# A change to a kernel

A Trainium2 kernel in raw Bass. Each change is traced through the code before it is run; then its result is given, and at the end why.

## The inputs

From the reference program:

~~~python
D_MODEL = 1024
BATCH = 1
SEQ = 512
DEPTH = 2
HEAD_DIM = 64
Q_BLOCK = 128
NORM_EPS = 1e-6
NEG_INF = -1e30
FORCE_SCORE = 1e4
DIFF_HEADS = D_MODEL // (2 * HEAD_DIM)
DIFF_QK_DIM = HEAD_DIM // 2
DIFF_V_DIM = HEAD_DIM
NSA_HEADS = D_MODEL // (2 * HEAD_DIM)
NSA_KV_GROUPS = 2
NSA_HEADS_PER_GROUP = NSA_HEADS // NSA_KV_GROUPS
NSA_CMP_BLOCK = 32
NSA_CMP_STRIDE = 16
NSA_SEL_BLOCK = 64
NSA_TOP_N = 16
NSA_WINDOW = 512
NSA_BRANCHES = 3
DIFF_QK_COLS = DIFF_HEADS * 2 * DIFF_QK_DIM
DIFF_V_COLS = DIFF_HEADS * DIFF_V_DIM
NSA_Q_COLS = NSA_HEADS * HEAD_DIM
NSA_KV_COLS = NSA_BRANCHES * 2 * NSA_KV_GROUPS * HEAD_DIM
NSA_GATE_COLS = NSA_BRANCHES * NSA_HEADS
IN_COLS = 2 * DIFF_QK_COLS + DIFF_V_COLS + NSA_Q_COLS + NSA_KV_COLS + NSA_GATE_COLS
ATTN_OUT = DIFF_V_COLS + NSA_Q_COLS
RWKV_HEAD = 64
RWKV_HEADS = D_MODEL // RWKV_HEAD
RWKV_DECAY_LORA = 64
RWKV_ICLR_LORA = 64
RWKV_GATE_LORA = 160
RWKV_LNX_EPS = 64e-5
N_GROUPS = 4
EXPERTS_PER_GROUP = 8
~~~

The reference program's inputs, by name, type and shape:

~~~text
x: float32 [1, 512, 1024]
mix_norm: float32 [2, 1024]
attn_w_in: float32 [1, 1024, 2840]
attn_gate_bias: float32 [1, 24]
diff_q_norm: float32 [1, 32]
diff_k_norm: float32 [1, 32]
diff_lambda: float32 [1, 4, 32]
diff_subln: float32 [1, 64]
nsa_q_norm: float32 [1, 64]
nsa_k_norm: float32 [1, 3, 64]
nsa_cmp_pe: float32 [1, 2, 32, 64]
nsa_cmp_w1: float32 [1, 2, 2048, 64]
nsa_cmp_w2: float32 [1, 2, 64, 64]
attn_w_out: float32 [1, 1024, 1024]
rwkv_mix: float32 [1, 6, 1024]
rwkv_w_r: float32 [1, 1024, 1024]
rwkv_w_k: float32 [1, 1024, 1024]
rwkv_w_v: float32 [1, 1024, 1024]
rwkv_decay_w0: float32 [1, 1024]
rwkv_decay_w1: float32 [1, 1024, 64]
rwkv_decay_w2: float32 [1, 64, 1024]
rwkv_iclr_a0: float32 [1, 1024]
rwkv_iclr_a1: float32 [1, 1024, 64]
rwkv_iclr_a2: float32 [1, 64, 1024]
rwkv_gate_g1: float32 [1, 1024, 160]
rwkv_gate_g2: float32 [1, 160, 1024]
rwkv_k_k: float32 [1, 1024]
rwkv_k_a: float32 [1, 1024]
rwkv_r_k: float32 [1, 1024]
rwkv_ln_w: float32 [1, 1024]
rwkv_ln_b: float32 [1, 1024]
rwkv_w_o: float32 [1, 1024, 1024]
ffn_norm: float32 [2, 1024]
router_group_w: float32 [2, 1024, 4]
router_group_b: float32 [2, 4]
router_expert_w: float32 [2, 1024, 32]
router_expert_b: float32 [2, 32]
expert_w_gate: float32 [2, 32, 1024, 256]
expert_w_up: float32 [2, 32, 1024, 256]
expert_w_down: float32 [2, 32, 256, 1024]
~~~

## The kernel

This version passes the check below. Parts that the changes do not touch are left out, as marked.

~~~python
import numpy as np
from contextlib import ExitStack, contextmanager
import concourse.bass as bass
from concourse import mybir
FP32 = mybir.dt.float32
BF16 = mybir.dt.bfloat16
I32 = mybir.dt.int32
U32 = mybir.dt.uint32
ALU = mybir.AluOpType
ACT = mybir.ActivationFunctionType
AX = mybir.AxisListType
P = 128
S = 512
D = 1024
TT = S // P
KT = D // P
EPS = 1e-6
BIG = 1e30
DQ0, DK0, DV0, NQ0, KV0, GT0, IN_COLS = 0, 512, 1024, 1536, 2048, 2816, 2840
IN_CHUNK = IN_COLS // 8
NCMP = 31
LAMBDA_INIT = 0.8 - 0.6
NE, NG, EPG, DE = 32, 4, 8, 256
CAP = 96
ROUNDS = -(-S // CAP)
LORA_G = 160
HEADS = 16
CH = 64
DECAY = float(np.exp(-0.5))
V_MIX0, V_MIX1, V_MU, V_W0, V_A0, V_KK, V_KA, V_RK, V_LNW, V_LNB = 0, 8, 16, 64, 72, 80, 88, 96, 104, 112
V_DQ, V_DK, V_NQ, V_NK0, V_NK1, V_NK2, V_SUB, V_ROWS = 120, 121, 122, 123, 124, 125, 126, 127
class Link:
    def __init__(self, eng, sem, base=0):
        self.eng, self.sem, self.base, self.n = eng, sem, base, 0
    def __call__(self, ins):
        self.n += 1
        ins.then_inc(self.sem, 1)
        self.eng.wait_ge(self.sem, self.base + self.n)
# ... lines 39 to 45 left out
def const_table():
# ... lines 47 to 72 left out
    selt = (2 * np.arange(KT)[None, :, None] + f // CH == np.arange(P)[:, None, None])
    parts["selt"] = selt.reshape(P, -1)
    where, at = {}, 0
    for name, a in parts.items():
# ... lines 77 to 82 stand in the diff
        singles = []
        for at, name, index in ((V_MIX0, "mix_norm", 0), (V_MIX1, "mix_norm", 1)):
            singles.append((rows[at:at + 8, :], ins[name][index].rearrange("(k p) -> k p", p=P)))
        singles.append((rows[V_MU:V_MU + 48, :], ins["rwkv_mix"][0].rearrange("j (k p) -> (j k) p", p=P)))
# ... lines 87 to 89 left out
        for at, src, n in ((V_DQ, ins["diff_q_norm"], 32), (V_DK, ins["diff_k_norm"], 32),
# ... lines 91 to 96 left out
        def _(sp):
            sp.dma_start(g.const[:], ins["const"]).then_inc(g.sig["const_in"], 16)
            for dst, src in singles[::2]:
                sp.dma_start(dst, src).then_inc(g.sig["vec_in"], 16)
        @block.scalar
        def _(act):
            act.dma_start(g.x[:], ins["x"][0].rearrange("(t p) d -> p t d", p=P)).then_inc(g.x_in, 16)
            for dst, src in singles[1::2]:
                act.dma_start(dst, src).then_inc(g.sig["vec_in"], 16)
            act.wait_ge(g.sig["vec_t"], 1)
            nc.scalar.activation(g.vec[:], g.ps[:, 0, 0:V_ROWS], ACT.Copy).then_inc(g.sig["vec_ready"], 1)
        @block.vector
        def _(dve):
            dve.wait_ge(g.sig["const_in"], 16)
            nc.vector.tensor_copy(g.identb[:], f("ident")).then_inc(g.sig["const_b"], 1)
            nc.vector.tensor_copy(g.negb[:], f("neg")).then_inc(g.sig["const_b"], 1)
            nc.vector.tensor_copy(g.cnegb[:], f("cneg")).then_inc(g.sig["const_b"], 1)
        @block.tensor
        def _(pe):
            pe.wait_ge(g.sig["const_in"], 16)
            pe.wait_ge(g.sig["vec_in"], 16 * len(singles))
            nc.tensor.transpose(g.ps[:, 0, 0:V_ROWS], rows[0:V_ROWS, :], f("ident")[0:V_ROWS, 0:V_ROWS]).then_inc(g.sig["vec_t"], 1)
def normalise(nc, g, xs, x_t, gains, strided, store=(), ready=None, besides=None):
    n = g.norms
    g.norms += 1
    with nc.sbuf_tensor(f"nsq{n}", [P, 2, D], FP32) as sq, nc.sbuf_tensor(f"nst{n}", [P, 3, TT], FP32) as st, \
# ... lines 123 to 126 left out
        def _(act):
            if n == 0:
                act.wait_ge(g.x_in, 16)
            for t in (0, 2):
                if t == 2:
                    act.wait_ge(g.n_sum[0], 2 * n + 1)
                nc.scalar.activation(sq[:, 0, :], g.x[:, t, :], ACT.Square,
                                     accum_out=st[:, 0, t:t + 1]).then_inc(g.n_sum[0], 1)
            act.wait_ge(g.n_ms, n + 1)
            nc.scalar.activation(st[:, 2, :], st[:, 1, :], ACT.Sqrt).then_inc(g.n_rms, 1)
            if store:
                act.wait_ge(g.n_xs, TT * (n + 1))
            for k in range(0, KT, 2):
# ... lines 140 to 142 left out
                nc.scalar.activation(x_t[:, k, :], g.ps[:, k, :], ACT.Copy,
                                     scale=gains[:, k:k + 1]).then_inc(g.n_ev, 1)
            for dst in store:
                act.dma_start(dst.rearrange("(t p) d -> p t d", p=P), xs[:]).then_inc(g.sig["xs_out"], 16)
        @block.vector
        def _(dve):
            if n == 0:
                dve.wait_ge(g.x_in, 16)
            for t in (1, 3):
                if t == 3:
                    dve.wait_ge(g.n_sum[1], 2 * n + 1)
                nc.vector.scalar_tensor_tensor(sq[:, 1, :], g.x[:, t, :], 1.0, g.x[:, t, :], ALU.mult, ALU.mult,
                                               accum_out=st[:, 0, t:t + 1]).then_inc(g.n_sum[1], 1)
            for both in range(2):
                dve.wait_ge(g.n_sum[both], 2 * n + 2)
            nc.vector.tensor_scalar(st[:, 1, :], st[:, 0, :], 1.0 / D, EPS, ALU.mult, ALU.add).then_inc(g.n_ms, 1)
            dve.wait_ge(g.n_rms, n + 1)
            nc.vector.reciprocal(st[:, 0, :], st[:, 2, :]).then_inc(g.n_rs, 1)
            dve.wait_ge(g.n_rs, n + 1)
            for t in range(TT):
                nc.vector.tensor_scalar(xs[:, t, :], g.x[:, t, :], st[:, 0, t:t + 1], None, ALU.mult).then_inc(g.n_xs, 1)
# ... lines 164 to 169 left out
        def _(pe):
            for t in range(TT):
                pe.wait_ge(g.n_xs, TT * n + t + 1)
                for k in range(KT):
                    src = xs[:, t, k:D:KT] if strided else xs[:, t, k * P:(k + 1) * P]
                    last = nc.tensor.transpose(g.ps[:, k, t * P:(t + 1) * P], src, g.view("ident"))
                    if t == TT - 1:
                        last.then_inc(g.n_tr, 1)
def load_in(sp, g, w, wt, b, c):
    sp.dma_start(wt[:, b], w.rearrange("(k p) (c n) -> c p k n", p=P, n=IN_CHUNK)[c]).then_inc(g.sig["win_in"][b], 16)
# ... lines 180 to 182 left out
        def _(sp):
            with sp.Fori(1, 4) as i:
                for b in range(2):
                    sp.wait_ge(g.sig["win_done"][b], 4 * i)
                    load_in(sp, g, w, wt, b, 2 * i + b)
        @block.tensor
        def _(pe):
            with pe.Fori(0, 4) as i:
                for b in range(2):
                    pe.wait_ge(g.sig["win_in"][b], 16 * i + 16)
                    for t in range(TT):
                        pe.wait_ge(g.sig["win_free"][b], i * 4 + t + 1)
                        for k in range(KT):
                            last = nc.tensor.matmul(g.ps[:, 4 * b + t, 0:IN_CHUNK], x_t[:, k, t * P:(t + 1) * P],
                                                    wt[:, b, k, :], start=(k == 0), stop=(k == KT - 1))
                        last.then_inc(g.sig["win_done"][b], 1)
# ... lines 199 to 204 left out
        def _(act):
            for _ in range(4):
                nc.scalar.nop().then_inc(g.sig["win_free"][0], 1)
            copies(act, lambda o, i: nc.scalar.activation(o, i, ACT.Copy), 0)
        @block.vector
        def _(dve):
            for _ in range(4):
                nc.vector.nop().then_inc(g.sig["win_free"][1], 1)
            copies(dve, nc.vector.tensor_copy, 1)
def head_norms(nc, g, h, ins, kt_sel, kt_win, kc_t, vc, rs, gates, lamv, qg, w_out):
    f = g.view
    with ExitStack() as mem:
        def sb(name, shape, dt=FP32):
            return mem.enter_context(nc.sbuf_tensor(name, shape, dt))
        sq = sb("hn_sq", [P, 2, 2304])
        ss = sb("hn_ss", [P, TT, 52])
        rms = sb("hn_rms", [P, TT, 52])
# ... lines 222 to 232 left out
        hid = sb("hn_hid", [P, 2, NCMP])
# ... lines 234 to 240 left out
        block = mem.enter_context(nc.Block())
        @block.sync
        def _(sp):
            sp.dma_start(gb[:], ins["attn_gate_bias"][0].partition_broadcast(P)).then_inc(g.sig["hn_small"], 16)
            sp.dma_start(lp[:], ins["diff_lambda"][0].partition_broadcast(P)).then_inc(g.sig["hn_small"], 16)
            for grp in range(2):
                sp.dma_start(pe_rows[:, 64 * grp:64 * grp + 64], pe_src).then_inc(g.sig["hn_pe"], 16)
                sp.dma_start(w2[64 * grp:64 * grp + 64], w2_src).then_inc(g.sig["hn_w"], 16)
                for v in range(2):
                    sp.dma_start(w1[64 * grp:64 * grp + 64, v], w1_src[v]).then_inc(g.sig["hn_w"], 16)
            load_out(sp, g, ins["attn_w_out"][0], w_out)
        @block.scalar
        def _(act):
            for t in range(TT):
                if t >= 2:
                    act.wait_ge(g.sig["hn_sum"], 2 * t - 2)
                nc.scalar.activation(sq[:, t % 2, 0:1024], h[:, t, 0:1024], ACT.Square).then_inc(g.sig["hn_sq"], 1)
                nc.scalar.activation(sq[:, t % 2, 1024:2304], h[:, t, NQ0:GT0], ACT.Square).then_inc(g.sig["hn_sq"], 1)
# ... lines 259 to 341 left out
        def _(pe):
# ... lines 343 to 351 left out
            for grp in range(2):
                q = slice(64 * grp, 64 * grp + 64)
                for v in range(2):
                    for l in range(32):
                        src = blk[q, v, 0, 0:NCMP, l] if l < 16 else blk[q, v, 1, 1:NCMP + 1, l - 16]
# ... lines 357 to 374 left out
def attention(nc, g, tag, sems, h, ocat, rs, qg, units, n_maps, kt_of, v_of, coef_of, stage, store):
# ... lines 376 to 382 left out
    with ExitStack() as mem:
        def sb(name, shape, dt=FP32):
            return mem.enter_context(nc.sbuf_tensor(tag + name, shape, dt))
# ... lines 386 to 395 left out
        block = mem.enter_context(nc.Block())
# ... lines 397 to 412 left out
        def _(pe):
            with pe.Fori(0, 4) as i:
# ... lines 415 to 433 left out
                def turn(u):
# ... lines 435 to 534 left out
def diff_attention(nc, g, h, ocat, rs, qg, lamv):
# ... lines 536 to 540 left out
    with ExitStack() as mem:
        def sb(name, shape, dt=FP32):
            return mem.enter_context(nc.sbuf_tensor("da_" + name, shape, dt))
# ... lines 544 to 550 left out
        block = mem.enter_context(nc.Block())
# ... lines 552 to 562 left out
        def _(pe):
            with pe.Fori(0, 4) as i:
# ... lines 565 to 578 left out
                def turn(p):
# ... lines 580 to 607 left out
        def _(act):
            with act.Fori(0, 4) as i:
                act.wait_ge(qt_t, i * 2 + 1)
                nc.scalar.activation(q_t[:], g.ps[:, 0, :], ACT.Copy, scale=qg[:, 0:1]).then_inc(kq_ev, 1)
                act.wait_ge(qt_t, i * 2 + 2)
                nc.scalar.activation(k_t[:], g.ps[:, 1, :], ACT.Copy, scale=g.vec[:, V_DK:V_DK + 1]).then_inc(kq_ev, 1)
# ... lines 614 to 628 left out
        def _(dve):
# ... lines 630 to 637 left out
            with dve.Fori(0, 4) as i:
# ... lines 639 to 650 left out
                def store(qt):
                    dve.wait_ge(pv, i * PAIRS + 2 * (qt + 1))
                    link(nc.vector.reciprocal(rec[:, 2 * qt:2 * qt + 2], sums[:, 4 * qt:4 * qt + 4:2]))
                    nc.vector.tensor_tensor(ocat[:, qt, bass.ds(i * P, P)].rearrange("p (m d) -> p m d", d=64),
                                            g.ps[:, 6 + qt % 2, 0:P].rearrange("p (m d) -> p m d", d=64),
                                            rec[:, 2 * qt:2 * qt + 2].unsqueeze(2).to_broadcast([P, 2, 64]), ALU.mult).then_inc(o_free, 1)
# ... lines 657 to 671 left out
def nsa_attention(nc, g, h, ocat, rs, qg, gates, kt_sel, kt_win, kc_t, vc):
# ... lines 673 to 689 left out
    def store_ops(i, qt, tmp):
        out = ocat[:, qt, 512:1024].rearrange("p (g j d) -> p g j d", g=2, j=4)[:, :, bass.ds(i, 1), :].squeeze(2)
        br = tmp[:].rearrange("p (g b) d -> p g b d", g=2)
        yield lambda: nc.vector.tensor_tensor(br[:, :, 0], br[:, :, 0], br[:, :, 1], ALU.add)
        yield lambda: nc.vector.tensor_tensor(out, br[:, :, 0], br[:, :, 2], ALU.add)
    attention(nc, g, "na_", g.na, h, ocat, rs, qg[:, 1:2], units, 6, dict(cmp=kc_t, sel=kt_sel, win=kt_win),
              value, coef, dict(ops=stage_ops, links=0), dict(ops=store_ops, links=5, n_cmp=8))
def load_out(sp, g, w, wt):
    w_v = w.rearrange("(k p) (c n) -> c p k n", p=P, n=S)
    for c in range(2):
        sp.dma_start(wt[:, c], w_v[c]).then_inc(g.sig["po_in"][c], 16)
def project_out(nc, g, wt, src, src_t, scales):
    f = g.view
    with nc.Block() as block:
        @block.tensor
        def _(pe):
            if src is not None:
                for k in range(KT):
                    for t in range(TT):
                        last = nc.tensor.transpose(g.ps[:, k, t * P:(t + 1) * P], src[:, t, k * P:(k + 1) * P], f("ident"))
                    last.then_inc(g.sig["po_tr"], 1)
                pe.wait_ge(g.sig["po_ev"][0], KT // 2)
                pe.wait_ge(g.sig["po_ev"][1], KT // 2)
            for c in range(2):
                pe.wait_ge(g.sig["po_in"][c], 16)
                for t in range(TT):
                    for k in range(KT):
                        last = nc.tensor.matmul(g.ps[:, TT * c + t, :], src_t[:, k, t * P:(t + 1) * P], wt[:, c, k, :],
                                                start=(k == 0), stop=(k == KT - 1))
                    last.then_inc(g.sig["po_mm"], 1)
        @block.scalar
        def _(act):
            if src is not None:
                for k in range(0, KT, 2):
                    act.wait_ge(g.sig["po_tr"], k + 1)
                    nc.scalar.activation(src_t[:, k], g.ps[:, k, :], ACT.Copy, scale=scales[k]).then_inc(g.sig["po_ev"][0], 1)
        @block.vector
        def _(dve):
            if src is not None:
                for k in range(1, KT, 2):
                    dve.wait_ge(g.sig["po_tr"], k + 1)
                    nc.vector.tensor_scalar(src_t[:, k], g.ps[:, k, :], scales[k], None, ALU.mult).then_inc(g.sig["po_ev"][1], 1)
            for c in range(2):
                for t in range(TT):
                    dve.wait_ge(g.sig["po_mm"], TT * c + t + 1)
                    xv = g.x[:, t, c * S:(c + 1) * S]
                    nc.vector.tensor_tensor(xv, g.ps[:, TT * c + t, :], xv, ALU.add).then_inc(g.sig["po_done"], 1)
def sub_norm(nc, g, ocat):
    with nc.sbuf_tensor("sn_sq", [P, TT, 512], FP32) as sq, nc.sbuf_tensor("sn_st", [P, 2, TT, 8], FP32) as st, \
            nc.sbuf_tensor("sn_rms", [P, TT, 8], FP32) as rms, nc.Block() as block:
        @block.scalar
        def _(act):
            nc.scalar.activation(sq[:], ocat[:, :, 0:512], ACT.Square).then_inc(g.sig["sn_sq"], 1)
            act.wait_ge(g.sig["sn_ms"], 1)
            nc.scalar.activation(rms[:], st[:, 1], ACT.Sqrt).then_inc(g.sig["sn_rms"], 1)
            nc.scalar.activation(g.subg[:, 0:1], g.vec[:, V_SUB:V_SUB + 1], ACT.Copy, scale=1.0 - LAMBDA_INIT).then_inc(g.sig["sn_rms"], 1)
        @block.vector
        def _(dve):
            link = Link(dve, g.sig["sn_link"])
            link(nc.vector.memset(g.subg[:, 1:2], 1.0))
            dve.wait_ge(g.sig["sn_sq"], 1)
            link(nc.vector.tensor_reduce(st[:, 0], sq[:].rearrange("p t (s d) -> p t s d", d=64), AX.X, ALU.add))
            nc.vector.tensor_scalar(st[:, 1], st[:, 0], 1.0 / 64, EPS, ALU.mult, ALU.add).then_inc(g.sig["sn_ms"], 1)
            dve.wait_ge(g.sig["sn_rms"], 1)
            link(nc.vector.reciprocal(st[:, 0], rms[:]))
            for t in range(TT):
                o = ocat[:, t, 0:512].rearrange("p (s d) -> p s d", d=64)
                link(nc.vector.tensor_tensor(o, o, st[:, 0, t].unsqueeze(2).to_broadcast([P, 8, 64]), ALU.mult))
def moe(nc, g, L, ins, out=None):
    f = g.view
    pairs = 2 * S
    xs_dram, y_dram, table = g.xs_dram[L], g.y_dram[L], g.table[L]
    with ExitStack() as mem:
        def sb(name, shape, dt=FP32):
            return mem.enter_context(nc.sbuf_tensor(f"m{L}_{name}", shape, dt))
        wg = [sb(f"wg{b}", [P, KT, DE]) for b in range(4)]
        wu = [sb(f"wu{b}", [P, KT, DE]) for b in range(4)]
        wd = [sb(f"wd{b}", [P, 2, D]) for b in range(4)]
# ... lines 768 to 778 left out
        with ExitStack() as routing:
# ... lines 780 to 783 left out
            def first_weights(block):
                @block.sync
                def _(sp):
                    sp.dma_start(gain[:], ins["ffn_norm"][L].rearrange("(p k) -> p k", k=KT)).then_inc(g.sig["gain_in"], 16)
                    sp.dma_start(wr[:, :, 0:NG], ins["router_group_w"][L].rearrange("(p k) e -> p k e", k=KT)).then_inc(g.sig["r_in"], 16)
                    sp.dma_start(wr[:, :, NG:], ins["router_expert_w"][L].rearrange("(p k) e -> p k e", k=KT)).then_inc(g.sig["r_in"], 16)
                    sp.dma_start(br[:, 0:NG], ins["router_group_b"][L].partition_broadcast(P)).then_inc(g.sig["r_in"], 16)
                    sp.dma_start(br[:, NG:], ins["router_expert_b"][L].partition_broadcast(P)).then_inc(g.sig["r_in"], 16)
                    sp.wait_ge(g.sig["r_fill"], 1)
                    sp.dma_start(table.rearrange("(p n) a -> p (n a)", p=P), fill[:]).then_inc(g.sig["r_empty"], 16)
                    for b in range(4):
                        load_expert(sp, b, b, g.sig["w_in"])
                @block.gpsimd
                def _(pool):
                    nc.gpsimd.memset(fill[:], 2 * S).then_inc(g.sig["r_fill"], 1)
            xs, x_t = rb("xs", [P, TT, D]), rb("xt", [P, KT, S])
# ... lines 800 to 812 stand in the diff
        act_g = [sb(f"ag{b}", [P, 2, CAP]) for b in range(2)]
        hid = [sb(f"hid{b}", [P, 2, CAP]) for b in range(2)]
        ysb = [sb(f"ysb{b}", [CAP, D]) for b in range(4)]
        m = dict(wg=wg, wu=wu, wd=wd, gain=gain, xg=xg, ids_g=ids_g, ids_s=ids_s, xg_t=xg_t, act_g=act_g, hid=hid,
                            ysb=ysb, xs_dram=xs_dram, y_dram=y_dram, table=table, load_expert=load_expert, idx_all=idx_all)
# ... lines 818 to 820 left out
def route(nc, g, L, wr, br, x_t, gate, n_max, table):
    f = g.view
    with ExitStack() as mem:
        def sb(name, shape, dt=FP32):
            return mem.enter_context(nc.sbuf_tensor(f"r{L}_{name}", shape, dt))
# ... lines 826 to 833 left out
        st = sb("st", [P, 12, TT])
# ... lines 835 to 839 left out
        block = mem.enter_context(nc.Block())
        @block.tensor
        def _(pe):
            pe.wait_ge(g.sig["r_in"], 64)
# ... lines 844 to 847 left out
            last.then_inc(g.sig["r_lg"], 1)
            pe.wait_ge(g.sig["r_both"], 1)
# ... lines 850 to 855 left out
            last.then_inc(g.sig["r_rank"], 1)
        @block.scalar
        def _(act):
            act.wait_ge(g.sig["r_sub"], 1)
            nc.scalar.activation(eg[:], eg[:], ACT.Exp).then_inc(g.sig["r_exp"], 1)
            act.wait_ge(g.sig["r_sub"], 2)
            nc.scalar.activation(st[:, 5], st[:, 4], ACT.Exp).then_inc(g.sig["r_exp"], 1)
        @block.vector
        def _(dve):
# ... lines 865 to 867 left out
            def first_max(src, n, iota, far, c_, onehot, m):
# ... lines 869 to 871 left out
                link(nc.vector.tensor_reduce(st[:, 11], c_, AX.X, ALU.min))
                link(nc.vector.tensor_tensor(onehot, c_, col(st[:, 11], n), ALU.is_equal))
            dve.wait_ge(g.sig["r_in"], 64)
            dve.wait_ge(g.sig["r_lg"], 1)
            link(nc.vector.tensor_tensor(lg[:], g.ps[:, 0, 0:256].rearrange("p (t e) -> p t e", e=64)[:, :, 0:NG + NE],
                                         br[:].unsqueeze(1).to_broadcast([P, TT, NG + NE]), ALU.add))
            first_max(lg[:, :, 0:NG], NG, "iota4", 8.0, cand4[:], one_g[:], st[:, 0])
            nc.vector.tensor_tensor(eg[:], lg[:, :, 0:NG], col(st[:, 0], NG), ALU.subtract).then_inc(g.sig["r_sub"], 1)
# ... lines 880 to 888 stand in the diff
            first_max(ml[:], NE, "iota32", 64.0, cand[:], pick[1][:], st[:, 3])
            nc.vector.tensor_tensor(both[:], pick[0][:], pick[1][:], ALU.add).then_inc(g.sig["r_both"], 1)
            nc.vector.tensor_tensor(st[:, 4], st[:, 3], st[:, 2], ALU.subtract).then_inc(g.sig["r_sub"], 1)
            dve.wait_ge(g.sig["r_exp"], 2)
            link(nc.vector.tensor_reduce(st[:, 6], eg[:], AX.X, ALU.add))
            link(nc.vector.tensor_scalar(st[:, 7], st[:, 5], 1.0, None, ALU.add))
            link(nc.vector.tensor_tensor(st[:, 8], st[:, 6], st[:, 7], ALU.mult))
            link(nc.vector.reciprocal(gate[:, 0], st[:, 8]))
            link(nc.vector.tensor_tensor(gate[:, 1], gate[:, 0], st[:, 5], ALU.mult))
            dve.wait_ge(g.sig["r_rank"], 1)
# ... lines 899 to 907 left out
            nc.vector.tensor_copy(slot_i[:], slot[:]).then_inc(g.sig["r_slot"], 1)
        @block.gpsimd
        def _(pool):
            pool.wait_ge(g.sig["r_empty"], 16)
            pool.wait_ge(g.sig["r_slot"], 1)
            for c in range(2):
                for t in range(TT):
                    pool.indirect_dma_start(out=table, out_offset=bass.IndirectOffsetOnAxis(ap=slot_i[:, c, t:t + 1], axis=0),
                                            in_=pair_i[:, c, t:t + 1], in_offset=None).then_inc(g.r_tab, 16)
            pool.wait_ge(g.r_tab, 16 * 8)
def experts(nc, g, L, n_max, m):
    f = g.view
    wg, wu, wd, gain, xg, ids_g, ids_s, xg_t = m["wg"], m["wu"], m["wd"], m["gain"], m["xg"], m["ids_g"], m["ids_s"], m["xg_t"]
    act_g, hid, ysb, xs_dram, y_dram, table, load_expert, idx_all = (
        m["act_g"], m["hid"], m["ysb"], m["xs_dram"], m["y_dram"], m["table"], m["load_expert"], m["idx_all"])
    more = n_max is not None
# ... lines 924 to 936 left out
    with nc.Block() as block:
        @block.sync
        def _(sp):
            def run(i, e4):
                for b in range(4):
                    sp.wait_ge(s["down"][b], i + (0 if not more else 1))
# ... lines 943 to 951 left out
        def _(pool):
            held = Held(pool, s["held"])
# ... lines 954 to 960 left out
            def ready(i, e4, b, first, last):
# ... lines 962 to 964 left out
                if not last:
                    pool.wait_ge(s["turn"], 8 * i + 2 * b + 2)
# ... lines 967 to 980 left out
            def one_round(r):
# ... lines 982 to 990 left out
                    gather(base, 0, b)
                one_pass(base, 0, first=True)
                with pool.Fori(1, PASSES - 1) as e4:
                    one_pass(e4 + base, e4)
# ... lines 995 to 1004 stand in the diff
            def turn(i, b):
                pe.wait_ge(s["rows"][b], 16 * i + 16)
                if b >= 2:
                    pe.wait_ge(s["up"], 4 * i + b - 1)
                    pe.wait_ge(s["xt"][b % 2], 4 * i + 2)
                for k in range(KT):
                    last = nc.tensor.transpose(g.ps[:, 2 * (b % 2) + k // 4, (k % 4) * CAP:(k % 4 + 1) * CAP],
                                               xg[b][:, k:D:KT], f("ident")[0:CAP, 0:CAP])
                    if k % 4 == 3:
                        last.then_inc(s["turn"], 1)
            def up(i, b):
                pe.wait_ge(s["w"][b], 48 * i + 48)
                pe.wait_ge(s["xt"][b % 2], 4 * i + 2 * (b // 2) + 2)
                if b >= 2:
                    pe.wait_ge(s["hid"], 4 * i + b - 1)
# ... lines 1020 to 1025 left out
                last.then_inc(s["up"], 1)
            def down(i, b):
                pe.wait_ge(s["hid"], 4 * i + b + 1)
# ... lines 1029 to 1048 left out
        def xt_out(eng, i, b, half):
            eng.wait_ge(s["turn"], 8 * i + 2 * b + half + 1)
            if b >= 2:
                eng.wait_ge(s["up"], 4 * i + b - 1)
# ... lines 1053 to 1057 left out
        def _(act):
            def silu(i, b):
                act.wait_ge(s["up"], 4 * i + b + 1)
                if b >= 2:
                    act.wait_ge(s["hid"], 4 * i + b - 1)
                nc.scalar.activation(act_g[b % 2][:], g.ps[:, 4 + b % 2, 0:2 * CAP].rearrange("p (j n) -> p j n", j=2),
                                     ACT.Silu).then_inc(s["silu"], 1)
            def y_out(i, b):
                act.wait_ge(s["y_free"][b], i + 1)
                act.wait_ge(s["half"], 4 * i + b + 1)
                nc.scalar.activation(ysb[b][:, 0:S], g.ps[0:CAP, 6, :], ACT.Copy).then_inc(s["y"][b], 1)
                act.wait_ge(s["down"][b], i + (2 if more else 1))
                nc.scalar.activation(ysb[b][:, S:D], g.ps[0:CAP, 7, :], ACT.Copy).then_inc(s["y"][b], 1)
# ... lines 1071 to 1078 left out
        def _(dve):
            def mix(i, b):
                dve.wait_ge(s["silu"], 4 * i + b + 1)
                if b >= 2:
                    dve.wait_ge(s["half"], 4 * i + b - 1)
                    dve.wait_ge(s["down"][b - 2], i + (2 if more else 1))
                nc.vector.tensor_tensor(hid[b % 2][:], act_g[b % 2][:],
                                        g.ps[:, 4 + b % 2, 2 * CAP:4 * CAP].rearrange("p (j n) -> p j n", j=2),
                                        ALU.mult).then_inc(s["hid"], 1)
# ... lines 1088 to 1098 left out
def combine(nc, g, L, gate, y_dram, out):
    with nc.sbuf_tensor(f"c{L}_y", [P, 2, TT, D], FP32) as y, nc.Block() as block:
        @block.sync
        def _(sp):
            src = y_dram.rearrange("(c t p) d -> p c t d", p=P, c=2)
            for t in range(TT):
                for c in range(2):
                    sp.dma_start(y[:, c, t], src[:, c, t]).then_inc(g.sig["y_in"][t], 16)
            if out is not None:
                dst = out[0].rearrange("(t p) d -> p t d", p=P)
                for t in range(TT):
                    sp.wait_ge(g.sig["y_add"], 2 * t + 2)
                    sp.dma_start(dst[:, t], g.x[:, t]).then_inc(g.sig["out_done"], 16)
                sp.wait_ge(g.sig["out_done"], 16 * TT)
        @block.vector
        def _(dve):
            for t in range(TT):
                dve.wait_ge(g.sig["y_in"][t], 32)
                for c in range(2):
                    nc.vector.scalar_tensor_tensor(g.x[:, t], y[:, c, t], gate[:, c, t:t + 1], g.x[:, t], ALU.mult,
                                                   ALU.add).then_inc(g.sig["y_add"], 1)
                    dve.wait_ge(g.sig["y_add"], 2 * t + c + 1)
def rwkv_layer(nc, g, ins):
    with signals(nc, "rw_", RWKV_SIGNALS, RWKV_GROUPS) as g.sig, ExitStack() as mem:
        def sb(name, shape, dt=FP32):
            return mem.enter_context(nc.sbuf_tensor("rw_" + name, shape, dt))
# ... lines 1125 to 1128 left out
        with ExitStack() as proj:
# ... lines 1130 to 1138 left out
                def _(sp):
                    rwkv_load(sp, g, ins, w)
            x_t = pb("xt", [P, KT, S])
            with nc.sbuf_tensor("rw_xs", [P, TT, D], FP32) as xs:
# ... lines 1143 to 1151 left out
BIG_NAMES = {0: "rwkv_w_r", 3: "rwkv_w_v", 2: "rwkv_w_k"}
def load_chunk(sp, g, ins, w, n):
    j, c = BIG_CHUNKS[n]
    src = ins[BIG_NAMES[j]][0].rearrange("(k p) (c n) -> c p k n", p=P, n=256)[c]
    sp.dma_start(w.big[:, n % 2], src).then_inc(g.sig["wt_in"][n % 2], 16)
# ... lines 1157 to 1166 left out
def rwkv_project(nc, g, ins, a, x_t, x0, w):
    ORDER = [1, 4, 5, 0, 3, 2]
    xj = [x0, a.kk]
    f = g.view
    with ExitStack() as mem:
        def sb(name, shape, dt=FP32):
            return mem.enter_context(nc.sbuf_tensor("rp_" + name, shape, dt))
        wt, w1, w2, g2 = w.big, w.w1, w.w2, w.g2
        omm = sb("omm", [P, 48])
        hid = {1: sb("hw", [64, S]), 4: sb("ha", [64, S])}
        hg = [sb("hga", [P, S]), sb("hgb", [LORA_G - P, S])]
        stage = sb("st", [P, 2, S])
        block = mem.enter_context(nc.Block())
# ... lines 1180 to 1186 left out
        def _(sp):
            for n in range(2, len(chunks)):
                last = at["p", chunks[n - 2][0], 2 * chunks[n - 2][1] + 1]
                sp.wait_ge(g.sig["pj_mm"], last + 1)
                load_chunk(sp, g, ins, w, n)
        @block.tensor
        def _(pe):
            pe.wait_ge(g.sig["lo_in"], 16 * 7)
            for n, (kind, j, k) in enumerate(outs):
# ... lines 1196 to 1198 left out
                if kind == "h":
                    src = xj[ORDER.index(j) % 2]
# ... lines 1201 to 1211 left out
                else:
                    src = xj[ORDER.index(j) % 2]
# ... lines 1214 to 1280 left out
def rwkv_keys(nc, g, a, tmp, tmp2):
    f = g.view
    with ExitStack() as mem:
        def sb(name, shape, dt=FP32):
            return mem.enter_context(nc.sbuf_tensor("rk_" + name, shape, dt))
        omka = sb("omka", [P, KT])
        norm = sb("norm", [HEADS, 3, S])
        bon = sb("bon", [P, 2, S])
        block = mem.enter_context(nc.Block())
# ... lines 1290 to 1312 left out
        def _(pool):
            pool.wait_ge(g.sig["k_om"], 1)
            pool.wait_ge(g.sig["k_raw"], KT)
            for k in range(KT):
                pool.wait_ge(g.sig["k_sqmm"], 1)
                nc.gpsimd.tensor_scalar(tmp[:, k], a.b[:, k], g.vec[:, V_KA + k:V_KA + k + 1], omka[:, k:k + 1],
                                        ALU.mult, ALU.add).then_inc(g.sig["k_new"], 1)
                pool.wait_ge(g.sig["k_new"], 2 * k + 1)
                nc.gpsimd.tensor_tensor(a.k[:, k], a.k[:, k], tmp[:, k], ALU.mult).then_inc(g.sig["k_new"], 1)
        @block.scalar
        def _(act):
            for k in range(KT):
                act.wait_ge(g.sig["k_raw"], k + 1)
                nc.scalar.activation(tmp[:, k], a.kk[:, k], ACT.Square).then_inc(g.sig["k_sq"], 1)
            act.wait_ge(g.sig["k_sqmm"], 1)
            nc.scalar.activation(norm[:, 0], g.ps[0:HEADS, 0, :], ACT.Sqrt).then_inc(g.sig["k_norm"], 1)
# ... lines 1329 to 1347 left out
        def _(sp):
            for k in range(KT):
                sp.wait_ge(g.sig["k_bv"], k + 1)
                sp.dma_start(g.bonus_dram[k], bon[:, k % 2]).then_inc(g.sig["bon_out"][k % 2], 16)
            sp.wait_ge(g.sig["bon_out"][0], 64)
            sp.wait_ge(g.sig["bon_out"][1], 64)
# ... lines 1354 to 1362 left out
def rwkv_chunks(nc, g, a):
# ... lines 1364 to 1367 left out
    with ExitStack() as mem:
        def sb(name, shape, dt=FP32):
            return mem.enter_context(nc.sbuf_tensor("rc_" + name, shape, dt))
# ... lines 1371 to 1375 left out
        state = sb("S", [P, KT, CH])
# ... lines 1377 to 1380 left out
        block = mem.enter_context(nc.Block())
# ... lines 1382 to 1398 left out
        def after(eng, i, step, half=1):
# ... lines 1400 to 1403 left out
        def _(pe):
            pe.wait_ge(g.sig["c_state"], 1)
            held = Held(pe, g.sig["c_held"])
# ... lines 1407 to 1520 left out
        def _(act):
            def copy(i, step, dst):
                turned = step in ("Bt", "Kt", "Vt")
                for half in range(2):
                    act.wait_ge(g.sig["c_mm"], 2 * (i * N + STEP_AT[step]) + half + 1)
                    src = (g.ps[:, first_bank(step, half), :].rearrange("p (k c) -> p k c", c=CH) if turned
# ... lines 1527 to 1539 left out
            with act.Fori(0, 4) as i:
# ... lines 1541 to 1545 left out
                for c in range(2):
# ... lines 1547 to 1553 left out
                    for half in range(2):
                        act.wait_ge(g.sig["c_tw"], 2 * t + half + 1)
                        nc.scalar.activation(part(U, half)[rows(c)], u_banks(half)[rows(c)], ACT.Copy).then_inc(g.sig["c_uc"], 1)
# ... lines 1557 to 1582 left out
        def _(dve):
# ... lines 1584 to 1596 left out
            with dve.Fori(0, 4) as i:
# ... lines 1598 to 1602 left out
                def masked(step, dst, mask):
                    for half in range(2):
                        dve.wait_ge(g.sig["c_mm"], 2 * (i * N + STEP_AT[step]) + half + 1)
                        nc.vector.tensor_tensor(part(dst, half), two_banks(step, half),
                                                f(mask).unsqueeze(1).unsqueeze(1).to_broadcast([P, 2, 4, CH]), ALU.mult).then_inc(g.sig["c_dve"], 1)
# ... lines 1608 to 1646 left out
def rwkv_finish(nc, g, a, w, w_o):
    f = g.view
    with ExitStack() as mem:
        def sb(name, shape, dt=FP32):
            return mem.enter_context(nc.sbuf_tensor("rf_" + name, shape, dt))
        sq = sb("sq", [P, 2, S])
        norm = sb("norm", [HEADS, 3, S])
        block = mem.enter_context(nc.Block())
        y, gate, bonus = a.r, a.k, a.v
        @block.sync
        def _(sp):
            sp.dma_start(gate[:], g.gate_dram.rearrange("k p s -> p k s")).then_inc(g.sig["f_gate"], 16)
            sp.dma_start(bonus[:], g.bonus_dram.rearrange("k p s -> p k s")).then_inc(g.sig["f_bonus"], 16)
            sp.dma_start(g.x[:], g.x_dram).then_inc(g.sig["x_back"], 16)
            load_out(sp, g, w, w_o)
            sp.wait_ge(g.sig["x_back"], 16)
# ... lines 1663 to 1680 left out
        def _(act):
            for k in range(KT):
# ... lines 1683 to 1685 left out
                nc.scalar.activation(sq[:, k % 2], y[:, k], ACT.Square).then_inc(g.sig["f_sq"], 1)
            act.wait_ge(g.sig["f_ms"], 1)
            nc.scalar.activation(norm[:, 1], norm[:, 0], ACT.Sqrt).then_inc(g.sig["f_std"], 1)
            for k in range(KT):
                act.wait_ge(g.sig["f_n"], k + 1)
                nc.scalar.activation(y[:, k], y[:, k], ACT.Identity, bias=g.vec[:, V_LNB + k:V_LNB + k + 1],
                                     scale=g.vec[:, V_LNW + k:V_LNW + k + 1]).then_inc(g.sig["f_ln"], 1)
        @block.vector
        def _(dve):
# ... lines 1695 to 1698 left out
            nc.vector.tensor_scalar(norm[:, 0], g.ps[0:HEADS, 0, :], 1.0 / CH, 64e-5, ALU.mult, ALU.add).then_inc(g.sig["f_ms"], 1)
            dve.wait_ge(g.sig["f_std"], 1)
            nc.vector.reciprocal(norm[:, 2], norm[:, 1]).then_inc(g.sig["f_inv"], 1)
# ... lines 1702 to 1709 left out
        def _(pool):
            pool.wait_ge(g.sig["f_bonus"], 16)
            for k in range(KT):
                pool.wait_ge(g.sig["f_ln"], k + 1)
                nc.gpsimd.tensor_tensor(y[:, k], y[:, k], bonus[:, k], ALU.add).then_inc(g.sig["f_b"], 1)
# ... lines 1715 to 1723 left out
        def _(pool):
            for s in made:
                pool.sem_clear(s)
    for s in made:
        nc.release_semaphore(s)
ATTENTION_SIGNALS = (
    "const_in", "vec_in", "vec_t", "vec_ready", "const_b",
    "hn_small", "hn_pe", "hn_w", "hn_sum", "hn_sq", "hn_ms", "hn_rms", "hn_gz", "hn_exp",
# ... lines 1732 to 1738 stand in the diff
    "k_om", "k_raw", "k_norm", "k_max", "k_inv", "k_bc", "k_kk", "k_new", "k_b", "k_rk", "k_bon", "k_bv", "k_sqmm", "k_sq",
    "c_mm", "c_act", "c_dve", "c_state", "c_zero", "c_exp", "c_f", "c_t0", "c_l", "c_u", "c_u2", "c_tw", "c_uc", "c_end", "c_ys", "c_ys2", "c_su",
# ... lines 1741 to 1749 stand in the diff
    with ExitStack() as mem:
        def sb(name, shape, dt=FP32):
            return mem.enter_context(nc.sbuf_tensor(name, shape, dt))
        g.const = sb("const", [P, max(b for _, b in where.values())])
        g.view = lambda name: g.const[:, where[name][0]:where[name][1]]
        g.identb, g.negb, g.cnegb = sb("identb", [P, P], BF16), sb("negb", [P, P], BF16), sb("cnegb", [P, TT * NCMP], BF16)
        g.x = sb("x", [P, TT, D])
        g.vec = sb("vec", [P, V_ROWS])
        g.subg = sb("subg", [P, 2])
        g.ps = mem.enter_context(nc.psum_tensor("ps", [P, 8, S], FP32))
        g.xs_dram = [nc.dram_tensor(f"xs_dram{L}", (2 * S, D), FP32, kind="Internal").ap() for L in range(2)]
        g.y_dram = [nc.dram_tensor(f"y_dram{L}", (2 * S, D), FP32, kind="Internal").ap() for L in range(2)]
        g.table = [nc.dram_tensor(f"table{L}", (ROUNDS * NE * CAP, 1), I32, kind="Internal").ap() for L in range(2)]
        g.x_dram = nc.dram_tensor("x_dram", (P, TT, D), FP32, kind="Internal").ap()
        g.gate_dram = nc.dram_tensor("gate_dram", (KT, P, S), FP32, kind="Internal").ap()
        g.bonus_dram = nc.dram_tensor("bonus_dram", (KT, P, S), FP32, kind="Internal").ap()
# ... lines 1766 to 1780 stand in the diff
        g.att_base = [0]
        def lb(name, shape, dt=FP32):
            return layer.enter_context(nc.sbuf_tensor(name, shape, dt))
        ocat = lb("ocat", [P, TT, D])
        w_out = lb("w_out", [P, 2, KT, S])
        with ExitStack() as att:
# ... lines 1787 to 1789 left out
            with nc.sbuf_tensor("w_in", [P, 2, KT, IN_CHUNK], FP32) as wt, nc.sbuf_tensor("xs0", [P, TT, D], FP32) as xs, \
                    nc.sbuf_tensor("xt0", [P, KT, S], FP32) as x_t:
                setup(nc, g, ins)
                def first_columns(block):
                    @block.sync
                    def _(sp):
                        for b in range(2):
                            load_in(sp, g, ins["attn_w_in"][0], wt, b, b)
                normalise(nc, g, xs, x_t, g.vec[:, V_MIX0:V_MIX0 + 8], False, besides=first_columns)
                project_in(nc, g, ins["attn_w_in"][0], wt, x_t, h)
            kt_sel, kt_win, kc_t = ab("kt_sel", [P, S]), ab("kt_win", [P, S]), ab("kc_t", [P, NCMP])
            vc = ab("vc", [NCMP, 2, 64])
            rs, gates, lamv, qg = ab("rs", [P, TT, 52]), ab("gates", [P, TT, 24]), ab("lamv", [P, 4]), ab("qg", [P, 2])
# ... lines 1803 to 1808 stand in the diff
        project_out(nc, g, w_out, ocat, o_t, scales)
def moe_layer(nc, g, L, ins, out=None):
    g.idx_in, g.r_tab = g.table_sems[L]
    with signals(nc, f"moe{L}_", MOE_SIGNALS, [("w_in", 4), ("y_in", TT)]) as g.sig:
        g.ex = []
        with ExitStack() as experts_signals:
            for more in range(2):
                s = experts_signals.enter_context(signals(nc, f"moe{L}_{more}_", EXPERT_SIGNALS, EXPERT_GROUPS + (() if not more else (("w", 4),))))
                s["rows"], s["scat"] = g.row_sems[L][more], g.scat_sems[L][more]
                if not more:
# ... lines 1819 to 1827 left out
def kernel(**inputs):
# ... lines 1829 to 1831 left out
    arrays, ins = {}, {}
    for name in INPUTS:
        a = np.ascontiguousarray(inputs[name])
        arrays[f"in_{name}"] = a
        ins[name] = nc.dram_tensor(f"in_{name}", a.shape, FP32, kind="ExternalInput").ap()
# ... lines 1837 to 1842 stand in the diff
~~~

## The check

Each version is built for the chip and then run in the instruction-level simulator with its race detector on. The run must end, and the outputs must be finite and agree with the reference within bounds. A version can fail by a data race, a semaphore race, a deadlock, NaN or inf, wrong values, a read of memory that it has not written, or a refusal by the build. The simulator fills memory that was never written with NaN and refuses most reads of bytes that still belong to an earlier tile. The race detector takes semaphore waits and drains, with what follows from them, as order. Queue order serves between TensorE's matmuls and transposes, except in the row-tile case below; on another engine it does not order a compute instruction's write after an earlier compute instruction's read, whatever the distance. It also counts as data races, when nothing orders them, two engines on one PSUM bank and 32-partition quadrant, reads included; two matmuls from different row tiles of one tiling mode into one bank and quadrant; and two Pool instructions in which different Q7 cores both read or both write the same 16 partitions, the cores being counted from each operand's start partition. A wait on an engine's compute instruction covers its earlier compute instructions. Most reads of SBUF or PSUM bytes last written under another tensor's name are refused, padding included.

## Change 1, to the kernel above

~~~diff
--- before.py
+++ after.py
@@ -77,6 +77,7 @@
         where[name] = (at, at + a.shape[1])
         at += a.shape[1]
     return np.concatenate([np.asarray(a, np.float32) for a in parts.values()], axis=1), where
+DEBUG = True
 def setup(nc, g, ins):
     f = g.view
     with nc.sbuf_tensor("rows", [P, P], FP32) as rows, nc.Block() as block:
@@ -800,13 +801,18 @@
             normalise(nc, g, xs, x_t, gain[:], True, store=(xs_dram[0:S], xs_dram[S:2 * S]), ready=(g.sig["gain_in"], 16),
                       besides=first_weights)
             route(nc, g, L, wr, br, x_t, gate, n_max, table)
+        xg = [sb(f"xg{b}", [CAP, D]) for b in range(4)]
         with nc.Block() as block:
             @block.gpsimd
             def _(pool):
                 pool.wait_ge(g.sig["xs_out"], 32)
                 pool.dma_start(idx_all[:], table[0:NE * CAP].rearrange("(p e) a -> p (e a)", e=NE)).then_inc(g.idx_in, 16)
                 pool.wait_ge(g.idx_in, 16)
-        xg = [sb(f"xg{b}", [CAP, D]) for b in range(4)]
+            @block.vector
+            def _(dve):
+                for b in range(4):
+                    nc.vector.memset(xg[b][:], 0.0).then_inc(g.sig["zero"], 1)
+                dve.wait_ge(g.sig["zero"], 4)
         ids_g = [sb(f"ids_g{b}", [CAP, 1], I32) for b in range(4)]
         ids_s = [sb(f"ids_s{b}", [CAP, 1], I32) for b in range(4)]
         xg_t = [sb(f"xgt{b}", [P, KT, CAP]) for b in range(2)]
@@ -880,9 +886,9 @@
             og = one_g[:].unsqueeze(3).to_broadcast([P, TT, NG, EPG])
             ml4, lg4 = (v.rearrange("p t (g e) -> p t g e", g=NG) for v in (ml[:], lg[:, :, NG:]))
             c4 = cand[:].rearrange("p t (g e) -> p t g e", g=NG)
-            for t in range(TT):
-                link(nc.vector.tensor_tensor(ml4[:, t], lg4[:, t], og[:, t], ALU.mult))
-                link(nc.vector.tensor_scalar(c4[:, t], og[:, t], -1.0, BIG, ALU.add, ALU.mult))
+            nc.vector.tensor_tensor(ml4, lg4, og, ALU.mult).then_inc(g.sig["r_ml"], 1)
+            link(nc.vector.tensor_scalar(c4, og, -1.0, BIG, ALU.add, ALU.mult))
+            dve.wait_ge(g.sig["r_ml"], 1)
             link(nc.vector.tensor_tensor(ml[:], ml[:], cand[:], ALU.add))
             first_max(ml[:], NE, "iota32", 64.0, cand[:], pick[0][:], st[:, 2])
             link(nc.vector.scalar_tensor_tensor(ml[:], pick[0][:], -2.0 * BIG, ml[:], ALU.mult, ALU.add))
@@ -995,10 +1001,6 @@
                 one_pass(base + PASSES - 1, PASSES - 1, last=True)
                 for b in range(4):
                     pool.wait_ge(s["scat"][b], 16 * (base + PASSES))
-            if not more:
-                for b in range(4):
-                    nc.gpsimd.memset(xg[b][:], 0.0).then_inc(s["zero"], 1)
-                pool.wait_ge(s["zero"], 4)
             rounds(pool, one_round)
         @block.tensor
         def _(pe):
@@ -1732,7 +1734,7 @@
     "hn_kt", "hn_kev", "hn_hid", "hn_hs", "hn_gu", "hn_th", "hn_cmp", "hn_kc", "hn_kms", "hn_krm",
     "hn_kct", "hn_kct2", "hn_link", "hn_kst", "hn_pet", "hn_raw", "hn_blk", "hn_gel", "hn_kn",
     "att_link", "sn_sq", "sn_ms", "sn_rms", "sn_link", "po_tr", "po_mm", "po_done")
-MOE_SIGNALS = ("gain_in", "r_in", "r_both", "r_sub", "r_exp", "r_lg", "r_rank", "r_fill", "r_empty", "r_slot",
+MOE_SIGNALS = ("gain_in", "r_in", "r_both", "r_sub", "r_exp", "r_lg", "r_rank", "r_fill", "r_empty", "r_ml", "zero", "r_slot",
                "r_link", "xs_out", "y_add", "out_done")
 RWKV_SIGNALS = (
     "po_tr", "po_mm", "po_done", "x_saved", "lo_in", "pj_mm", "pj_ev", "xj_mix", "xj_scaled", "omm", "scanned",
@@ -1741,9 +1743,9 @@
     "c_yu", "c_y", "c_st1", "c_st2", "c_held", "f_gate", "f_bonus", "x_back", "f_c", "f_mean", "f_sq", "f_var", "f_inv", "f_n",
     "f_bc", "f_ms", "f_std", "f_ln", "f_b", "f_y")
 RWKV_GROUPS = (("po_in", 2), ("po_ev", 2), ("wt_in", 2), ("gate_out", 2), ("bon_out", 2), ("c_staged", 5))
-EXPERT_SIGNALS = ("held", "up", "hid", "silu", "half", "turn", "zero")
+EXPERT_SIGNALS = ("held", "up", "hid", "silu", "half", "turn")
 EXPERT_GROUPS = (("down", 4), ("ids", 4), ("y", 4), ("y_free", 4), ("xt", 2))
-def build(nc, ins, out):
+def build(nc, ins, out, dbg=None):
     _, where = const_table()
     g = Shared()
     g.norms = 0
@@ -1766,15 +1768,27 @@
         g.x_in, g.n_ms, g.n_rms, g.n_rs, g.n_xs, g.n_tr, g.n_ev = (
             mem.enter_context(nc.semaphore(name)) for name in ("x_in", "n_ms", "n_rms", "n_rs", "n_xs", "n_tr", "n_ev"))
         g.n_sum = [mem.enter_context(nc.semaphore(f"n_sum{b}")) for b in range(2)]
+        dbg_at = [0]
+        def snap_x(src):
+            if dbg is not None:
+                with nc.Block() as block:
+                    @block.sync
+                    def _(sp):
+                        sp.dma_start(dbg[dbg_at[0]], src).then_inc(g.x_in, 16)
+                        sp.wait_ge(g.x_in, 32 + 16 * dbg_at[0])
+                dbg_at[0] += 1
         g.table_sems = [[mem.enter_context(nc.semaphore(f"{name}{L}")) for name in ("idx_in", "r_tab")] for L in range(2)]
         g.row_sems, g.scat_sems = (
             [[[mem.enter_context(nc.semaphore(f"{name}{L}{more}{b}")) for b in range(4)] for more in range(2)] for L in range(2)]
             for name in ("rows", "scat"))
-        attention_layer(nc, g, ins)
+        attention_layer(nc, g, ins, snap_x)
+        snap_x(g.x[:])
         moe_layer(nc, g, 0, ins)
+        snap_x(g.x[:])
         rwkv_layer(nc, g, ins)
+        snap_x(g.x[:])
         moe_layer(nc, g, 1, ins, out)
-def attention_layer(nc, g, ins):
+def attention_layer(nc, g, ins, snap_x):
     groups = [("win_in", 2), ("win_done", 2), ("win_free", 2), ("po_in", 2), ("po_ev", 2), ("da", 12), ("na", 12)]
     with signals(nc, "att_", ATTENTION_SIGNALS, groups) as g.sig, ExitStack() as layer:
         g.da, g.na = ((*s[:4], (s[4], s[5]), *s[6:]) for s in (g.sig["da"], g.sig["na"]))
@@ -1803,6 +1817,7 @@
             head_norms(nc, g, h, ins, kt_sel, kt_win, kc_t, vc, rs, gates, lamv, qg, w_out)
             diff_attention(nc, g, h, ocat, rs, qg, lamv)
             nsa_attention(nc, g, h, ocat, rs, qg, gates, kt_sel, kt_win, kc_t, vc)
+        snap_x(ocat[:])
         sub_norm(nc, g, ocat)
         o_t = lb("o_t", [P, KT, S])
         scales = [g.subg[:, 0:1]] * 4 + [g.subg[:, 1:2]] * 4
@@ -1837,6 +1852,7 @@
     arrays["in_const"] = const_table()[0]
     ins["const"] = nc.dram_tensor("in_const", arrays["in_const"].shape, FP32, kind="ExternalInput").ap()
     out = nc.dram_tensor("out", (1, S, D), FP32, kind="ExternalOutput").ap()
-    build(nc, ins, out)
+    dbg = nc.dram_tensor("dbg", (8, P, TT, D), FP32, kind="ExternalOutput").ap() if DEBUG else None
+    build(nc, ins, out, dbg)
     result = run_bass_kernel_spmd(nc, [arrays], core_ids=[0])
     return result.results[0]["out"]
~~~

### Trace

1. Hunks in order.
   - `DEBUG = True`: a module flag, no memory.
   - `moe`: `xg` (four `[CAP, D]` FP32 tiles, 4096 bytes per partition each) is now allocated before the index block. That block gains a vector body with four memsets of `xg[b]` on `g.sig["zero"]`.
   - `route`: the loop over `t` with eight links becomes one `tensor_tensor` (`r_ml`), one linked `tensor_scalar` and a wait on `r_ml`. It touches `ml`, `lg`, `one_g`, `cand`.
   - `experts`: the Pool memsets of `xg` and their wait on `s["zero"]` go.
   - Signal lists: `r_ml` and `zero` join MOE_SIGNALS; `zero` leaves EXPERT_SIGNALS.
   - `build`, `attention_layer`, `kernel`: `dbg` DRAM tensor `(8, P, TT, D)` and `snap_x`, four calls, on `g.x_in`.

2. Semaphore supply. MOE_SIGNALS gains 2 per layer. EXPERT_SIGNALS loses 1, but is instantiated for `more` = 0 and 1, so it loses 2. The net is 0 while both sets are open. `g.x_in` already exists. No count grows.

3. Route operands. `ml4` is `[128, 4, 4, 8]`, and `lg4` is the same shape with t step 36 (NG + NE), g step 8, e step 1. `og` has steps 4, 1, 0. Is an operand with a partition dim and three free dims legal for `tensor_tensor`? The Trainium skill's page on DVE scalar operands gives that instruction three 3-D patterns, and the SBUF page counts the partitions apart from the step/num pairs. Three free dims fit. All are in SBUF and start at partition 0, so no cross-quadrant pair exists. `tensor_scalar` on `c4` with `og` has the same dims and an output of the same shape.

4. Route order on DVE. The multiply reads `one_g`, whose last writer in `first_max` is linked, and `lg`, also linked. The next instruction writes `cand` and reads `one_g`: it shares no written bytes with the multiply. It is linked. Then `dve.wait_ge(g.sig["r_ml"], 1)` precedes the add that reads `ml` and `cand`. Both producers are covered. Values: selected group, `lg*1 + 0`; another group, `0 + (-1)*1e30`. Those equal the old per-`t` results. `Link` counts its own calls, so seven fewer links shift its waits equally. `r_ml` has one increment and one wait per layer set. This hunk closes.

5. `snap_x`. `g.x_in` stands at 16 after `act.dma_start(g.x[:], ...).then_inc(g.x_in, 16)`. Calls: k = 0 waits 32, k = 1 waits 48, k = 2 waits 64, k = 3 waits 80, each after one DMA of 16. Could a wait be met by another DMA's increments? Each call waits for its own full count before the Block ends, so only one DMA is in flight on that semaphore. The only other waits, `act.wait_ge(g.x_in, 16)` and its DVE twin at `n == 0`, belong to the first normalise, before any snap.

6. `snap_x` data. `ocat` is `[P, TT, D]`, matching `dbg[0]`. It is written by `diff_attention` (columns 0 to 511) and `nsa_attention` (512 to 1023) in earlier Blocks. `sub_norm` rewrites `ocat` in a later Block, after the SP wait. `g.x` is handled likewise. Rows 4 to 7 of `dbg` stay unwritten; the returned array is `results[0]["out"]` alone, so they do not reach the compared value through the printed lines.

7. `xg` placement. Before and after, `xg` is the first `sb` allocation following the close of `with ExitStack() as routing`, and a Block takes no SBUF. So its space is unchanged: 4 x 4096 = 16384 bytes per partition, out of what routing released. What lived there? Routing held `xs` (`[P, TT, D]`, 4 x 1024 x 4 = 16384 bytes) and `x_t` (16384 bytes), after the small tiles of the unprinted lines. From printed uses, `wr` takes 8 x 36 x 4 = 1152 bytes, `br` 36 x 4 = 144, and `fill` 6*32*96/128 x 4 = 576. If all of those are routing tiles, `xs` begins about 1872 bytes into the released region. If none is, it begins at 0. Either way, with the released space taken from its base, `xg` (0 to 16383) and `xs` (from at most about 1872) overlap widely.

8. Who still touches `xs` then? In `normalise`, the store is `act.dma_start(dst..., xs[:]).then_inc(g.sig["xs_out"], 16)`, issued twice for `xs_dram[0:S]` and `xs_dram[S:2*S]`. No ACT wait follows it in that body; the next printed line opens the vector body. The source bytes are read until `xs_out` reaches 32. The end of the Block orders engine instructions, but the Trainium skill's DMA page gives the completion semaphore as the ordering a kernel author has for a DMA. The issuer's progress says nothing of the data.

9. Does anything in `route` wait for `xs_out`? PE waits `r_in` and `r_both`. ACT waits `r_sub`. Printed DVE waits are `r_in`, `r_lg`, `r_exp`, `r_rank`. Pool waits `r_empty`, `r_slot` and `g.r_tab` at 128. None names `xs_out`, and the table scatters are other DMAs on another queue, so their completion implies nothing about the two stores. The only printed wait is `pool.wait_ge(g.sig["xs_out"], 32)`, in the index block.

10. The memset's order against those reads. Index block, new form: Pool waits `xs_out` 32, starts the table load and waits `g.idx_in`. DVE, in the same Block, begins at once with `nc.vector.memset(xg[0][:], 0.0)`, then b = 1, 2, 3, then waits `zero` at 4. No DVE wait on `xs_out` or on Pool stands before the first memset. So a write of the bytes of `xs` through `xg[0]` (bytes 0 to 4095, partitions 0 to 95) is unordered against the DMA read of `xs[:, 0, :]`; `xg[1]`, `xg[2]` and `xg[3]` cover the rest. In the old code the memsets stood in the `experts` Block, after the index block in which Pool itself had waited `xs_out`, so the order existed.

11. Could elapsed time save it? Routing lasts long enough that the stores are probably finished in simulated time, so values may be right. The detector takes order from waits and drains, not from time. A drain of ACT covers its engine instructions; a DMA it started runs on the DMA engines.

12. Remaining place: after the memsets. `dve.wait_ge(g.sig["zero"], 4)` and the Block's end precede the gathers into `xg` in `experts`, so gather against memset is ordered. The memset is FP32 zero in SBUF on 96 partitions, legal for DVE. Other users of `s["zero"]` could stand only in unprinted lines.

13. Weighing. Route, snapshots, semaphore supply and the gather order close. One fault stands: the DVE zeroing of `xg` moved beside, instead of after, the `xs_out` wait, while `xg` reuses space released by `xs`. It does not depend on the schedule as a detector sees it, and it is met in the first `moe_layer`. The residual doubt is the unprinted allocations and lines of `normalise`. The forecast is a data race between the memset of `xg` and the DMA store reading `xs`.

Verdict before the run: it fails with a data race (chance of passing: 13 in 100).

### Result

The version failed with a data race.

~~~text
RaceCondition: Single-core race (core 0)
WRITE(m0_xg0) without proper synchronization with prior op READ(m0_xs) that updates moe0_xs_out to 32, but this WRITE only waited on moe0_xs_out >= 0. The prior op is SDMA packets on HWDGE queue of Activation (qActDynamicHW) engines 0,1,2,3,4,5,6,7,8,9,10,11,12,13,14,15 (#16 on engine 0).
Prior Instruction I-2794 : ACT DMACopy out=[dt.float32@xs_dram0_set+524288:[[1024, 128], [131072, 4], [1, 1024]]] in=[dt.float32@m0_xs_set:[[4096, 128], [1024, 4], [1, 1024]]] queue=qActDynamicHW mode=Copy oob_is_err=True cce_op=AluOpType.bypass single_packet=False ant_dge_precooked=True  update:S[moe0_xs_out]+=16
Current Instruction I-3060 : DVE Memset out=[dt.float32@m0_xg0_set:[[1024, 96], [1, 1024]]] mode=Const constant=0  update:S[moe0_zero]++1
~~~

## Trying a fix

Step 10 found this fault. I-3060 is the first memset, on `m0_xg0`; I-2794 is the second store from `m0_xs`, to offset 524288, which brings `moe0_xs_out` to 32. The `>= 0` is DVE's missing wait. DVE itself needs `xs_out` at 32 before `xg[0]`.

~~~diff
--- before.py
+++ after.py
@@ -811,4 +811,5 @@
             @block.vector
             def _(dve):
+                dve.wait_ge(g.sig["xs_out"], 32)
                 for b in range(4):
                     nc.vector.memset(xg[b][:], 0.0).then_inc(g.sig["zero"], 1)
~~~

Two stores of 16 bring `xs_out` to exactly 32, so the wait ends and orders all four memsets after both reads of `xs`, in each layer. Pool's own wait stays, and no semaphore or space is added. The memsets still end before the gathers in `experts`. Residual risks are a fault hidden behind this stop: the later snapshots, the unwritten rows 4 to 7 of `dbg`, or an unprinted use of `zero`. They weigh little. Chance of passing: 88 in 100.

The patched version passed the check.

The run confirms that the added wait was the missing order and that no later fault stops the check; the patched version was not run on a chip. The patch cures the fault. It gives up only the overlap of the memsets with the two stores; they may still run beside Pool's table load, and the rest of the change stays. By reading the code, moving the memsets to a later Block would also serve, through Pool's wait and the end of the index Block (not run), so DVE's own wait is not the only cure. No run tested the route rewrite or `snap_x` alone.

## Why change 1 failed

The rule comes from the message and the Trainium skill's DMA page: an engine's write over the source of a DMA must be ordered after the DMA's completion; here, with the stores on ACT's HWDGE queue, that is after the full completion count, by that engine's own wait or through another engine's wait that is ordered before the write. Before the change, the memsets ran on Pool, in a later Block than Pool's own wait for that count.

On a chip nothing orders the pair either. A late store would write zeros into `xs_dram`, which the experts read as token rows. The time spent in `route` probably hides it (not run).

The trace in hindsight. The forecast of a data race was right, and steps 8 to 10 decided it. Recounted: 4 × 4096 = 16384; 1152 + 144 + 576 = 1872; `x_in` waits of 32, 48, 64 and 80; seven fewer links.

Step 10 is false in "`xg[1]`, `xg[2]` and `xg[3]` cover the rest": the tiles have 96 partitions and `xs` has 128, so partitions 96 to 127 are never written by the memsets. Step 9's list of printed DVE waits omits `r_ml`, which the diff adds to `route`; it is not a wait on `xs_out` either, so the conclusion stands.

Step 7 estimated placement from left-out allocations; the message's pair of tiles settles that they overlap. The patched version keeps the route rewrite and `snap_x` and passes, so no second fault showed in the check.

To carry over. When a write moves to another engine or Block, away from the wait that used to precede it, and its tile reuses released SBUF, check that the write is still ordered after the full count of every DMA that may still read the old tile, for example by the new engine's own wait or through another engine's.
